# A change to a kernel

A Trainium2 kernel in raw Bass for eight cores. Each change is traced through the code before it is run; then its result is given, and at the end why.

## The inputs

From the reference program:

~~~python
D_MODEL = 1024
BATCH = 1
SEQ = 512
DEPTH = 2
N_EVEN = (DEPTH + 1) // 2
N_ODD = DEPTH // 2
D_FF = 2816
MIX_WIDTH = D_MODEL
ATTN_WIDTH = MIX_WIDTH // 2
DIFF_HEADS = 4
DIFF_HEAD_DIM = ATTN_WIDTH // (2 * DIFF_HEADS)
DIFF_V_DIM = 2 * DIFF_HEAD_DIM
POOL_WIDTH = MIX_WIDTH - ATTN_WIDTH
POOL_GROUPS = 4
POOL_GROUP_DIM = POOL_WIDTH // POOL_GROUPS
POOL_WINDOWS = (2, 4, 8, 16)
EVEN_IN = 3 * ATTN_WIDTH + POOL_WIDTH
CONV_WIDTH = 3
CONV_DIM = D_MODEL
Q_BLOCK = 128
EPS = 1e-6
kernel_name = "hybrid_diffattn_pool_shortconv_macaron"
_drawn_inputs = setup_inputs
def setup_inputs(seed: int = 0) -> dict:
    key = jax.random.key(seed)
    ks = iter(jax.random.split(key, 32))
    f32 = jnp.float32
    def nrm(shape, fan_in):
        return jax.random.normal(next(ks), shape, f32) * (fan_in ** -0.5)
    def gain(shape):
        return jnp.ones(shape, f32) + 0.05 * jax.random.normal(next(ks), shape, f32)
    return {
        "x": jax.random.normal(next(ks), (BATCH, SEQ, D_MODEL), f32),
        "ffn1_norm": gain((DEPTH, D_MODEL)),
        "ffn1_w_gate": nrm((DEPTH, D_MODEL, D_FF), D_MODEL),
        "ffn1_w_up": nrm((DEPTH, D_MODEL, D_FF), D_MODEL),
        "ffn1_w_down": nrm((DEPTH, D_FF, D_MODEL), D_FF),
        "ffn2_norm": gain((DEPTH, D_MODEL)),
        "ffn2_w_gate": nrm((DEPTH, D_MODEL, D_FF), D_MODEL),
        "ffn2_w_up": nrm((DEPTH, D_MODEL, D_FF), D_MODEL),
        "ffn2_w_down": nrm((DEPTH, D_FF, D_MODEL), D_FF),
        "mix_norm": gain((DEPTH, D_MODEL)),
        "even_w_in": nrm((N_EVEN, D_MODEL, EVEN_IN), D_MODEL),
        "even_w_out": nrm((N_EVEN, MIX_WIDTH, D_MODEL), MIX_WIDTH),
        "q_gain": gain((N_EVEN, DIFF_HEAD_DIM)),
        "k_gain": gain((N_EVEN, DIFF_HEAD_DIM)),
        "subln_gain": gain((N_EVEN, DIFF_V_DIM)),
        "lambda_q1": 0.1 * jax.random.normal(next(ks), (N_EVEN, DIFF_HEAD_DIM), f32),
        "lambda_k1": 0.1 * jax.random.normal(next(ks), (N_EVEN, DIFF_HEAD_DIM), f32),
        "lambda_q2": 0.1 * jax.random.normal(next(ks), (N_EVEN, DIFF_HEAD_DIM), f32),
        "lambda_k2": 0.1 * jax.random.normal(next(ks), (N_EVEN, DIFF_HEAD_DIM), f32),
        "w_pool": nrm((N_EVEN, POOL_GROUPS, POOL_GROUP_DIM, POOL_GROUP_DIM), POOL_GROUP_DIM),
        "pool_scale": gain((N_EVEN, POOL_WIDTH)),
        "odd_w_in": nrm((N_ODD, D_MODEL, 3 * CONV_DIM), D_MODEL),
        "conv_w": nrm((N_ODD, CONV_WIDTH, CONV_DIM), CONV_WIDTH),
        "odd_w_out": nrm((N_ODD, CONV_DIM, D_MODEL), CONV_DIM),
    }
def setup_inputs(seed=0):
    import zlib
    import numpy as np
    out = dict(_drawn_inputs(seed))
    spreads = {}
    factors = {'lambda_k2': 3.644}
    for name, (base, spread) in spreads.items():
        noise = np.random.default_rng([zlib.crc32(name.encode()), seed]).standard_normal(out[name].shape)
        drawn = base * np.exp(spread * noise) if base else spread * noise
        out[name] = __import__('jax').numpy.asarray(drawn.astype(out[name].dtype))
    for name, factor in factors.items():
        out[name] = (out[name] * factor).astype(out[name].dtype)
    return out
~~~

## The kernel

This version passes the check below. Parts that the changes do not touch are left out, as marked.

~~~python
from contextlib import ExitStack
import numpy as np
from concourse import mybir
F32 = mybir.dt.float32
F32R = mybir.dt.float32r
ALU = mybir.AluOpType
ACT = mybir.ActivationFunctionType
AX_X = mybir.AxisListType.X
CORES = 8
P = 128
D = 1024
T = 512
FF = 2816
NB = D // P
TB = T // P
FT = FF // P
GROUPS = (4, 3, 3, 3, 3, 3, 3)
HEADS = 4
HD = 64
WINDOWS = (2, 4, 8, 16)
CONV = 3
EPS = 1e-6
X_BLOCKS = (0, 1, 2, 4, 6, 8)
LAM_INIT = 0.8 - 0.6
MASKED = -1e30
OWN = T // CORES
ROWS = OWN + CONV - 1
POOL_ROWS = ROWS + max(WINDOWS) - 1
UNIT = 8 * P
CHUNK = 512
HALVES = D // CHUNK
HALF_NB = NB // 2
CHUNKS = [(c, min(CHUNK, FF - c)) for c in range(0, FF, CHUNK)]
RAW = 20
GX_SLOTS = 8
X_SLOTS = 2
EXTRA = GX_SLOTS + X_SLOTS
SPLIT = 4
MORE_SPLIT = 3
LAG = 2
LEAD = 3
PAIR_LEAD = 5
LAST_LEAD = 7
FFN_UNITS = 3 * D * FF // (P * UNIT)
U_GU = [3 * sum(GROUPS[:q]) for q in range(len(GROUPS))]
U_DOWN = [u + 2 * tiles for u, tiles in zip(U_GU, GROUPS)]
U_K = FFN_UNITS
U_Q = U_K + 4
U_V = U_Q + 4
U_U = U_V + 4
U_EVEN_OUT = U_U + 4
U_FFN = [U_EVEN_OUT + 8, U_EVEN_OUT + 8 + FFN_UNITS]
U_ODD = U_FFN[1] + FFN_UNITS
U_ODD_OUT = U_ODD + 24
U_FFN.append(U_ODD_OUT + 8)
ODD_ORDER = (("c", 0), ("h", 0), ("c", 1), ("h", 1), ("b", 0), ("b", 1))
ODD_END = {which: U_ODD + 4 * (i + 1) for i, which in enumerate(ODD_ORDER)}
ODD_END["c", 0] += 2
UNITS = U_FFN[2] + FFN_UNITS
FFN_GU = 2 * NB * FF // UNIT
FFN_DOWN = FFN_UNITS - FFN_GU
FIRST_EXTRA = U_U + RAW
BEFORE_X = 10
FIRST_MORE = U_EVEN_OUT + 4
MORE_OVER_H = 2
WHOLE = {U_EVEN_OUT, U_EVEN_OUT + 1, U_FFN[0], U_FFN[0] + 4}
WHOLE |= {U_ODD + u for u in (9, 14)} | {U_ODD_OUT + u for u in (1, 5)}
WHOLE |= {U_FFN[2] + u for u in (1, 3, 4, 9, 17, 25, 33)}
N_NORMS = 6
COL_CONV = N_NORMS * NB
COL_PSCALE = COL_CONV + CONV * NB
COL_QGAIN = COL_PSCALE + HEADS
COL_KGAIN, COL_SUB, N_COLS = COL_QGAIN + 1, COL_QGAIN + 2, COL_QGAIN + 3
# ... lines 74 to 80 stand in the diff
KV_BANK, Q_BANK, STAT_BANK, U_BANK = 0, 4, 5, 7
X_OWN_BANK = 6
KT_BANKS = (6, 7)
QT_BANK = 4
SCORE_BANK = 4
POOL_BANK = 7
WT_BANKS = (6, 6, 3, 3)
O_BANKS, OT_BANKS = (0, 2), (1, 3)
EVEN_OUT = ((0, 4), (0, 6), (1, 4), (0, 0), (1, 0), (0, 2), (1, 6), (1, 2))
PAIR_HEADS = 2
TURN_BANKS = (4, 5)
RES_BANKS = (6, 7)
ODD_BANKS = ((0, 1, 2), (6, 7, 3))
ZT_BANK, BT_BANK = 4, 5
FACTOR_BANK = 3
def tile_bank(t):
    return (*GATE_BANKS, DOWN_BANKS[0])[t] if t <= FIRST_TILES else GATE_BANKS[(t - FIRST_TILES - 1) % 2]
def tile_end(t, u, kinds):
    return u + kinds if t >= FIRST_TILES else len(FIRST_KS)
def down_order(tiles):
    early = range(len(DOWN_BANKS))
    return ([(m, k) for m in early for k in range(tiles - 1)] + [(m, tiles - 1) for m in early]
            + [(m, k) for m in range(len(DOWN_BANKS), NB) for k in range(tiles)])
def stream_plan():
    units = []
    def tile(name, layer, col):
        units.append([(name, layer, k, col, P) for k in range(NB)])
    def rows(name, layer, k, nk, col, width=CHUNK):
        units.append([(name, layer, k + j, col, width) for j in range(nk)])
    def chunk(name, layer, col, width=CHUNK, ks=(0, NB)):
        nk = UNIT // width
        for k in range(ks[0], ks[1], nk):
            rows(name, layer, k, nk, col, width)
    def ffn(which, layer):
        gate, up, down = (f"{which}_w_{kind}" for kind in ("gate", "up", "down"))
        for ks in ((0, HALF_NB), (HALF_NB, NB)):
            chunk(gate, layer, 0, CHUNK, ks)
            chunk(up, layer, 0, CHUNK, ks)
        for col, width in CHUNKS[1:]:
            chunk(gate, layer, col, width)
            chunk(up, layer, col, width)
        for n in range(HALVES):
            chunk(down, layer, n * CHUNK, CHUNK, (0, FT))
    def out_projection(name, order):
        for ks in order:
            for n in range(HALVES):
                chunk(name, 0, n * CHUNK, CHUNK, ks)
    for q, n in enumerate(GROUPS):
        first = sum(GROUPS[:q])
        if q == 0:
            for ks in FIRST_KS:
                units.append([(f"ffn1_w_{kind}", 0, k, t * P, P)
                              for k in ks for t in range(FIRST_TILES) for kind in ("gate", "up")])
        for t in range(max(first, FIRST_TILES), first + n):
            for kind in ("gate", "up"):
                tile(f"ffn1_w_{kind}", 0, t * P)
        tiles = [("ffn1_w_down", 0, first + k, m * P, P) for m, k in down_order(n)]
        for i in range(0, len(tiles), UNIT // P):
            units.append(tiles[i:i + UNIT // P])
    for col in (1, 0, 2, 3):
        chunk("even_w_in", 0, col * CHUNK)
    for n, k in EVEN_OUT:
        rows("even_w_out", 0, k, 2, n * CHUNK)
    ffn("ffn2", 0)
    ffn("ffn1", 1)
    for which, half in ODD_ORDER:
        col = "bch".index(which) * D + half * CHUNK
        if (which, half) == ("c", 0):
            for ks in ((0, HALF_NB), (HALF_NB, NB)):
                chunk("odd_w_in", 0, col, CHUNK, ks)
                chunk("odd_w_in", 0, col + D, CHUNK, ks)
        elif (which, half) != ("h", 0):
            chunk("odd_w_in", 0, col)
    out_projection("odd_w_out", ((0, HALF_NB), (HALF_NB, NB)))
    ffn("ffn2", 1)
    return units
def raw_slots():
    slots, uses, before = [], [], []
    last, count = {}, {}
    oldest = [u % RAW for u in sorted(range(FIRST_EXTRA, FIRST_EXTRA + RAW), key=lambda u: u + 3 * (u - RAW in WHOLE))]
    ring = []
    for i in range(GX_SLOTS // 2):
        ring += [RAW + 2 * i, RAW + 2 * i + 1, oldest[i]]
    ring += oldest[GX_SLOTS // 2:BEFORE_X] + [RAW + GX_SLOTS + i for i in range(X_SLOTS)] + oldest[BEFORE_X:]
    for u in range(UNITS):
        slot = u % RAW if u < FIRST_EXTRA else ring[(u - FIRST_EXTRA) % len(ring)]
        slots.append(slot)
        uses.append(count.get(slot, 0))
        before.append(last.get(slot))
        count[slot] = count.get(slot, 0) + 1
        last[slot] = u
    return slots, uses, before
def split_slots():
    slots, before, counts, last = [], [], [], {}
    count, first = 0, None
    for u in range(UNITS):
        if u in WHOLE:
            slots.append(None)
            before.append(None)
        else:
            if u < FIRST_MORE:
                slot = count % SPLIT
            else:
                first = count if first is None else first
                at = (count - first) % (SPLIT + MORE_SPLIT)
                slot = SPLIT + MORE_SPLIT - 1 - at if at < MORE_SPLIT else (first + at - MORE_SPLIT) % SPLIT
            slots.append(slot)
            before.append(last.get(slot))
            last[slot] = u
            count += 1
        counts.append(count)
    return slots, before, counts
def build(nc, x_in, stream, params, w_pool, lambdas, mask_in, windows_in, ident_in, pairs_in, halo_in, out):
    raw_slot, raw_use, slot_before = raw_slots()
    split_slot, split_before, split_count = split_slots()
    with ExitStack() as ctx:
        def sb(name, shape, dt=F32):
            return ctx.enter_context(nc.sbuf_tensor(name, shape, dt))
        def sem(name):
            return ctx.enter_context(nc.semaphore(name))
        with ExitStack() as later:
            def second_part(name, shape, dt=F32):
                return later.enter_context(nc.sbuf_tensor(name, shape, dt))
            raw_more = second_part("raw_more", [P, EXTRA, UNIT])
            split_more = second_part("split_more", [P, MORE_SPLIT, 2, UNIT], F32R)
        gx = sb("gx", [P, NB, 2, T], F32R)
        with ExitStack() as over_x:
            values = over_x.enter_context(nc.sbuf_tensor("values", [P, TB, T], F32))
            probs = over_x.enter_context(nc.sbuf_tensor("probs", [ROWS, 2, 2, T], F32))
        x = sb("x", [P, NB, T])
        with ExitStack() as over_h:
            def attention(name, shape):
                return over_h.enter_context(nc.sbuf_tensor(name, shape, F32))
            qk_tok = attention("qk_tok", [P, TB + 1, T])
            qk_square = attention("qk_square", [P, 2, T])
            qT = attention("qT", [P, HEADS, ROWS])
        h = sb("h", [P, GROUPS[0], 2, T], F32R)
        raw = sb("raw", [P, RAW, UNIT])
        whi = sb("whi", [P, SPLIT, UNIT], F32R)
        wlo = sb("wlo", [P, SPLIT, UNIT], F32R)
        with nc.sbuf_tensor("hs", [P, FT, 2, ROWS], F32R) as hs:
            pass
        with nc.sbuf_tensor("hs_pairs", [P, FT, 2, OWN], F32R) as hs_pairs:
            pass
        with nc.sbuf_tensor("kT", [P, HEADS, T], F32) as kT:
            pass
        R = sb("R", [P, T])
# ... lines 228 to 233 stand in the diff
        with nc.sbuf_tensor("wT", [P, HEADS, TB, ROWS], F32) as wT:
            pass
        gs = sb("gs", [P, NB, 2, ROWS], F32R)
        with nc.sbuf_tensor("pool_w", [P, HEADS, P], F32) as pool_w:
            pass
        ys = sb("ys", [P, NB, 2, ROWS], F32R)
        g32 = sb("g32", [P, NB, ROWS])
        x_tok = sb("x_tok", [ROWS, D])
        with ExitStack() as over_tok:
            over_tok.enter_context(nc.sbuf_tensor("other_tok", [P, 3, CHUNK], F32))
            gx_own = over_tok.enter_context(nc.sbuf_tensor("gx_own", [P, NB, 2, POOL_ROWS], F32R))
        act_tok = sb("act_tok", [P, 2, CHUNK])
        hid_tok = sb("hid_tok", [P, 2, CHUNK])
        square_tok = sb("square_tok", [P, 2, CHUNK])
        u_tok = hid_tok[0:POOL_ROWS, 0, :]
        mask = act_tok[0:ROWS, 0, :]
        windows = act_tok[0:POOL_ROWS, 1, 0:HEADS * ROWS].rearrange("p (a n) -> p a n", n=ROWS)
        pairs = sb("pairs", [P, OWN])
        repeat = sb("repeat", [OWN, P])
        ident = sb("ident", [P, P])
        ones = sb("ones", [P, P])
        halo = sb("halo", [P, 1])
        cols = sb("cols", [P, N_COLS])
        ms4, Rc = (sb(n, [P, TB]) for n in ("ms4", "Rc"))
        qk_ss, qk_ms, qk_rs = (sb(n, [P, TB + 1, 2 * HEADS]) for n in ("qk_ss", "qk_ms", "qk_rs"))
        o_ss, o_ms, o_rs = (sb(n, [ROWS, HEADS]) for n in ("o_ss", "o_ms", "o_rs"))
        ss, ms1, R2 = (sb(n, [ROWS, w]) for n, w in (("ss", 2), ("ms1", 1), ("R2", 1)))
        R2_pairs = sb("R2_pairs", [P, 1])
        warm = sb("warm", [P, 1])
        minus_half = sb("minus_half", [P, 2 * HEADS])
        mx, nbias, sums, rec = (sb(n, [ROWS, 2, 2]) for n in ("mx", "nbias", "sums", "rec"))
        lam_rows = sb("lam_rows", [ROWS, 4, HD])
        lam_prod = sb("lam_prod", [ROWS, 2, HD])
        lam_sum = sb("lam_sum", [ROWS, 2])
        lam_exp = sb("lam_exp", [ROWS, 2])
        lam_pair = sb("lam_pair", [ROWS, 2])
        sub_gain = sb("sub_gain", [P, 1])
        zb = sb("zb", [P, HALVES, HALF_NB, ROWS])
        ps = ctx.enter_context(nc.psum_tensor("ps", [P, 8, T], F32))
        raw_in = [sem(f"raw_in{i}") for i in range(RAW + EXTRA)]
        x_in_done = [sem(f"x_in{i}") for i in range(len(X_BLOCKS) - 1)]
        first_half, hi_first, lo_first = (sem(n) for n in ("first_half", "hi_first", "lo_first"))
        cols_in, consts_in, stored = (sem(n) for n in ("cols_in", "consts_in", "stored"))
        (consts, hi_done, lo_done, w_used, xhi_done, sq_done, acc_zero, sq_added, gx_ready,
         norm_spread, norm_ms, norm_root, norm_diagonal, norm_ps, norm_ready, gate_scaled, up_scaled,
         silu_done, h_new, hhi_done,
         h_ready, down_ps, x_new, gx_own_ready, kv_ps) = (sem(n) for n in (
             "consts hi_done lo_done w_used xhi_done sq_done acc_zero sq_added gx_ready "
             "norm_spread norm_ms norm_root norm_diagonal norm_ps norm_ready gate_scaled up_scaled "
             "silu_done h_new hhi_done "
             "h_ready down_ps x_new gx_own_ready kv_ps").split())
        (lam_sum_ready, lam_exp_ready, norm_stats, rc_ms, rc_ready, qk_squared, qk_summed, qk_factors,
         qk_normed, x_own_ps, x_own_ready, u_taken, kT_ps, kT_ready, qT_ps, qT_ready, v_ready,
         scores_ready, bias_ready, exp_done, probs_ready, wT_ps, wT_ready, o_ps, o_squared, o_summed, o_factors,
         o_normed, oT_ps, y_hi, y_ready, pooled_ps, pooled_ready, pool_ps, pool_scaled, pool_hi,
         pool_ready) = (sem(n) for n in (
             "lam_sum_ready lam_exp_ready norm_stats rc_ms rc_ready qk_squared qk_summed qk_factors "
             "qk_normed x_own_ps x_own_ready u_taken kT_ps kT_ready qT_ps qT_ready v_ready "
             "scores_ready bias_ready exp_done probs_ready wT_ps wT_ready o_ps o_squared o_summed o_factors "
             "o_normed oT_ps y_hi y_ready pooled_ps pooled_ready pool_ps pool_scaled pool_hi "
             "pool_ready").split())
        (tok_new, tok_squared, tok_norm, xT_ps, g32_new, ghi_done, gs_ready, tok_silu,
         hid_new, hidT_ps, hs_hi, hs_ready, c_taken, z_new, b_taken, zT_ps, bT_ps, z_taken, conv_new, conv_hi,
         conv_ready, factor_ps, factor_ready, pair_gate, pair_up, pair_ps, pair_silu, pair_new, pair_hi,
         pair_ready, pair_low, step, pool_step) = (sem(n) for n in (
             "tok_new tok_squared tok_norm xT_ps g32_new ghi_done gs_ready tok_silu "
             "hid_new hidT_ps hs_hi hs_ready c_taken z_new b_taken zT_ps bT_ps z_taken conv_new conv_hi "
             "conv_ready factor_ps factor_ready pair_gate pair_up pair_ps pair_silu pair_new pair_hi "
             "pair_ready pair_low step pool_step").split())
        def raw_unit(u):
            slot = raw_slot[u]
            return raw[:, slot, :] if slot < RAW else raw_more[:, slot - RAW, :]
        def split_unit(u):
            slot = split_slot[u]
            if slot < SPLIT:
                return whi[:, slot, :], wlo[:, slot, :]
            return split_more[:, slot - SPLIT, 0, :], split_more[:, slot - SPLIT, 1, :]
        def splittable(u, used):
            return u < UNITS and (split_before[u] is None or split_before[u] < used)
        def down_last(q, m):
            i = down_order(GROUPS[q]).index((m, GROUPS[q] - 1))
            return U_DOWN[q] + i // (UNIT // P), i % (UNIT // P) == UNIT // P - 1
        def down_count(q, m):
            blocks = [(g, b) for g in range(q + 1) for b in range(NB) if g < q or b <= m]
            return sum(not down_last(g, b)[1] for g, b in blocks)
        def hidden_count(f, c):
            return len(CHUNKS) * f + c + 1
        def up_end(f, c):
            return U_FFN[f] + sum(2 * NB * width // UNIT for _, width in CHUNKS[:c + 1])
        def gate_end(f, c):
            return up_end(f, c) - (NB * CHUNKS[c][1] // UNIT if c else HALF_NB * CHUNK // UNIT)
        def turn_end(s, n):
            if s in (0, 3):
                return (U_EVEN_OUT, U_ODD_OUT)[s // 3] + 6 + 2 * n
# ... lines 328 to 333 stand in the diff
        @block.sync
        def _(sp):
            def load(u):
                if slot_before[u] in WHOLE:
                    sp.wait_ge(w_used, slot_before[u] + 1)
                elif slot_before[u] is not None:
                    sp.wait_ge(lo_done, split_count[slot_before[u]])
                elif RAW <= raw_slot[u] < RAW + GX_SLOTS:
                    sp.wait_ge(w_used, U_V + (raw_slot[u] - RAW) // 2 + 1)
                elif raw_slot[u] == RAW + GX_SLOTS:
                    sp.wait_ge(o_ps, HEADS)
                sp.dma_start(raw_unit(u), stream[u]).then_inc(raw_in[raw_slot[u]], 16)
            def x_blocks(i):
                own = slice(X_BLOCKS[i], X_BLOCKS[i + 1])
                sp.dma_start(x[:, own, :], x_in[:, own, :]).then_inc(x_in_done[i], 16)
            sp.dma_start(raw_unit(0)[:, 0:CHUNK], stream[0, :, 0:CHUNK]).then_inc(first_half, 16)
            sp.dma_start(raw_unit(0)[:, CHUNK:], stream[0, :, CHUNK:]).then_inc(raw_in[raw_slot[0]], 16)
            x_blocks(1)
            for u in range(1, len(FIRST_KS)):
                load(u)
                x_blocks(u + 1)
            for dst, src in ((lam_rows[:, :, :], lambdas), (ident[:, :], ident_in), (mask, mask_in),
                             (windows, windows_in), (pool_w[:, :, :], w_pool), (halo[:, :], halo_in),
# ... lines 357 to 362 stand in the diff
                sp.dma_start(out[:, n * CHUNK:(n + 1) * CHUNK],
                             x_tok[0:OWN, n * CHUNK:(n + 1) * CHUNK]).then_inc(stored, 16)
            sp.wait_ge(stored, 16 * HALVES)
        N_CONSTS = 8 * 16
        @block.gpsimd
# ... lines 368 to 374 stand in the diff
                    pool.tensor_tensor(Rc[:, :], ms4[:, :], minus_half[:, 0:TB], ALU.pow).then_inc(norm_root, 1)
                pool.memset(acc[:, :], 0.0).then_inc(acc_zero, 1)
                pool.wait_ge(acc_zero, r + 1)
                for m in range(NB):
                    pool.wait_ge(sq_done, NB * r + m + 1)
                    pool.tensor_tensor(acc[:, :], acc[:, :], squares[:, m % 2, :],
                                       ALU.add).then_inc(sq_added, 1)
                    pool.wait_ge(sq_added, NB * r + m + 1)
            steps = [0]
            def then(instruction):
                steps[0] += 1
                instruction.then_inc(pool_step, 1)
                pool.wait_ge(pool_step, steps[0])
            def inverse_root(r, mean, total, count, power):
                then(pool.tensor_scalar(mean, total, 1.0 / count, EPS, ALU.mult, ALU.add))
                return pool.tensor_tensor(r, mean, power, ALU.pow)
            pool.wait_ge(rc_ms, 1)
            pool.tensor_tensor(Rc[:, :], ms4[:, :], minus_half[:, 0:TB], ALU.pow).then_inc(rc_ready, 1)
            for i in range(TB + 1):
                rows = P if i < TB else ROWS
                pool.wait_ge(qk_summed, i + 1)
                inverse_root(qk_rs[0:rows, i, :], qk_ms[0:rows, i, :], qk_ss[0:rows, i, :], HD,
                             minus_half[0:rows, :]).then_inc(qk_factors, 1)
            for i in range(HEADS // PAIR_HEADS):
                own = slice(i * PAIR_HEADS, (i + 1) * PAIR_HEADS)
                pool.wait_ge(o_summed, i + 1)
                inverse_root(o_rs[:, own], o_ms[:, own], o_ss[:, own], P,
                             minus_half[0:ROWS, 0:PAIR_HEADS]).then_inc(o_factors, 1)
            for s in range(len(TURN_NORM)):
                pool.wait_ge(tok_squared, 2 * s + 2)
                then(pool.tensor_tensor(ms1[:, :], ss[:, 0:1], ss[:, 1:2], ALU.add))
                inverse_root(R2[:, :], ms1[:, :], ms1[:, :], D, minus_half[0:ROWS, 0:1]).then_inc(tok_norm, 1)
        @block.tensor
        def _(pe):
            def wait_unit(u):
                if u in WHOLE:
                    pe.wait_ge(raw_in[raw_slot[u]], 16 * (raw_use[u] + 1))
                else:
                    pe.wait_ge(lo_done, split_count[u])
            def whole_product(dst, k, rows, u, i, width, begin, end):
                return pe.matmul(dst, g32[:, k, 0:rows], raw_unit(u)[:, i * width:(i + 1) * width], start=begin, stop=end)
            def tile_product(dst, u, i, moving_hi, moving_lo, begin, end):
                hi, lo = (w[:, i * P:(i + 1) * P] for w in split_unit(u))
                pe.matmul(dst, hi, moving_hi, start=begin, stop=False)
                pe.matmul(dst, hi, moving_lo, start=False, stop=False)
                return pe.matmul(dst, lo, moving_hi, start=False, stop=end)
            def row_product(dst, tokens_hi, tokens_lo, u, i, width, begin, end):
                hi, lo = (w[:, i * width:(i + 1) * width] for w in split_unit(u))
                pe.matmul(dst, tokens_hi, hi, start=begin, stop=False)
                pe.matmul(dst, tokens_hi, lo, start=False, stop=False)
                return pe.matmul(dst, tokens_lo, hi, start=False, stop=end)
            def pair_units(bank, tokens, u, ks, n_k, width=CHUNK):
                per_unit = UNIT // width
                dst = ps[:, bank, 0:width]
                for j, k in enumerate(range(*ks)):
                    if j % per_unit == 0:
                        wait_unit(u)
                    if u in WHOLE:
                        done = whole_product(ps[0:OWN, bank, 0:width], k, OWN, u, j % per_unit, width, False, False)
                    else:
                        hi, lo = (w[:, j % per_unit * width:(j % per_unit + 1) * width] for w in split_unit(u))
                        both = tokens[:, k, :, :].rearrange("p a n -> p (a n)")
                        pe.matmul(dst, both, hi, start=k == 0, stop=False)
                        done = pe.matmul(dst, both, lo, start=False, stop=k == n_k - 1)
                    if j % per_unit == per_unit - 1:
                        done.then_inc(w_used, 1)
                        u += 1
                return u
            def row_units(bank, tokens, u, ks, n_k, width=CHUNK, rows=ROWS, first_k=0, last_k=None):
                per_unit = UNIT // width
                last_k = n_k - 1 if last_k is None else last_k
                for j, k in enumerate(range(*ks)):
                    if j % per_unit == 0:
                        wait_unit(u)
                    dst, begin, end = ps[0:rows, bank, 0:width], k == first_k, k == last_k
                    if u in WHOLE:
                        done = whole_product(dst, k, rows, u, j % per_unit, width, begin, end)
                    else:
                        done = row_product(dst, tokens[:, k, 0, 0:rows], tokens[:, k, 1, 0:rows], u, j % per_unit,
                                           width, begin, end)
                    if j % per_unit == per_unit - 1:
                        done.then_inc(w_used, 1)
                        u += 1
                return u
            def square_sums(bank, signal):
                for tb in range(TB):
                    done = pe.matmul(ps[:, bank, tb:tb + 1], acc[:, tb * P:(tb + 1) * P], ones[:, 0:1],
                                     start=True, stop=True)
                done.then_inc(signal, 1)
            def first_tiles():
                banks = [tile_bank(t) + kind for t in range(FIRST_TILES) for kind in range(2)]
                hi, lo = split_unit(0)
                pe.wait_ge(hi_first, 1)
                pe.wait_ge(xhi_done, 1)
                for i, bank in enumerate(banks):
                    pe.matmul(ps[:, bank, :], hi[:, i * P:(i + 1) * P], gx[:, 0, 0, :], start=True, stop=False)
                pe.wait_ge(gx_ready, 1)
                for i, bank in enumerate(banks):
                    pe.matmul(ps[:, bank, :], hi[:, i * P:(i + 1) * P], gx[:, 0, 1, :], start=False, stop=False)
                pe.wait_ge(lo_first, 1)
                for i, bank in enumerate(banks):
                    pe.matmul(ps[:, bank, :], lo[:, i * P:(i + 1) * P], gx[:, 0, 0, :], start=False, stop=False)
                for u, ks in enumerate(FIRST_KS):
                    if u == len(FIRST_KS) - 1:
                        pe.wait_ge(sq_added, NB)
                        square_sums(SPREAD_BANK, norm_spread)
                    wait_unit(u)
                    for k in ks[u == 0:]:
                        pe.wait_ge(gx_ready, k + 1)
                        for i, bank in enumerate(banks):
                            done = tile_product(ps[:, bank, :], u, k % 2 * len(banks) + i,
                                                gx[:, k, 0, :], gx[:, k, 1, :], False, k == NB - 1)
                    done.then_inc(w_used, 1)
                pe.wait_ge(norm_diagonal, 1)
                pe.matmul(ps[:, SPREAD_BANK, :], ones[:, :], gbuf[:, :], start=True, stop=True).then_inc(norm_ps, 1)
            def gate_up(t, u):
                if t > FIRST_TILES:
                    pe.wait_ge(up_scaled, t - 1 if t > FIRST_TILES + 2 else t - FIRST_TILES)
                for kind in range(2):
                    wait_unit(u + kind)
                    for k in range(NB):
                        done = tile_product(ps[:, tile_bank(t) + kind, :], u + kind, k,
                                            gx[:, k, 0, :], gx[:, k, 1, :], k == 0, k == NB - 1)
                    done.then_inc(w_used, 1)
            def down(q, u0):
                tiles, per_unit = GROUPS[q], UNIT // P
                if q == 0:
                    pe.wait_ge(up_scaled, FIRST_TILES + 1)
                for i, (m, k) in enumerate(down_order(tiles)):
                    tile = NB * q + m
                    if k == 0 and tile >= len(DOWN_BANKS):
                        pe.wait_ge(x_new, tile - len(DOWN_BANKS) + 1)
                    if i % per_unit == 0:
                        wait_unit(u0 + i // per_unit)
                    if m == 0:
                        pe.wait_ge(h_ready, sum(GROUPS[:q]) + k + 1)
                    done = tile_product(ps[:, DOWN_BANKS[tile % len(DOWN_BANKS)], :], u0 + i // per_unit, i % per_unit,
                                        h[:, k, 0, :], h[:, k, 1, :], k == 0, k == tiles - 1)
                    if i % per_unit == per_unit - 1:
# ... lines 514 to 522 stand in the diff
                    if q or t >= FIRST_TILES:
                        gate_up(sum(GROUPS[:q]) + t, U_GU[q] + 2 * t)
                down(q, U_DOWN[q])
            def all_tokens(u0, j):
                wait_unit(u0 + j)
                ks = (2 * j, 2 * j + 1)
                if j < NB // 2 - 1:
                    order = [(k, tb) for k in ks for tb in range(TB)]
                else:
                    order = [(k, tb) for tb in range(TB) for k in ks]
                pe.wait_ge(gx_ready, NB + ks[1] + 1)
                for k, tb in order:
                    own = slice(tb * P, (tb + 1) * P)
                    done = row_product(ps[:, KV_BANK + tb, :], gx[:, k, 0, own], gx[:, k, 1, own],
                                       u0 + j, k - ks[0], CHUNK, k == 0, k == NB - 1)
                    if k == NB - 1 and tb < TB - 1:
                        done.then_inc(kv_ps, 1)
                done.then_inc(w_used, 1)
            pe.wait_ge(up_scaled, FT)
            for j in range(4):
                if j == 2:
                    pe.wait_ge(x_new, len(GROUPS) * NB)
                    pe.wait_ge(sq_added, 2 * NB)
                    square_sums(STAT_BANK, norm_stats)
                all_tokens(U_K, j)
            row_units(Q_BANK, gx, U_Q, (0, NB), NB)
            pe.wait_ge(consts_in, N_CONSTS)
            for m in range(NB):
                done = pe.transpose(ps[0:ROWS, X_OWN_BANK + m // HALF_NB, m % HALF_NB * P:(m % HALF_NB + 1) * P],
                                    x[:, m, 0:ROWS], ident[:, :])
            done.then_inc(x_own_ps, 1)
            pe.wait_ge(gx_own_ready, 1)
            pe.wait_ge(qk_squared, TB)
            all_tokens(U_V, 0)
            def scores(hd):
                if hd:
                    pe.wait_ge(exp_done, hd)
                for c in range(2):
                    part = slice(c * HD, (c + 1) * HD)
                    done = pe.matmul(ps[0:ROWS, SCORE_BANK + c, :], qT[part, hd, :], kT[part, hd, :],
                                     start=True, stop=True)
                done.then_inc(scores_ready, 1)
            def transpose_weights(hd):
                pe.wait_ge(probs_ready, hd + 1)
                if hd:
                    pe.wait_ge(wT_ready, hd)
                for kb in range(TB):
                    done = pe.transpose(ps[:, WT_BANKS[hd], kb * ROWS:(kb + 1) * ROWS],
                                        probs[:, hd % 2, 0, kb * P:(kb + 1) * P], ident[0:ROWS, 0:ROWS])
                done.then_inc(wT_ps, 1)
            def weigh_values(hd):
                pe.wait_ge(wT_ready, hd + 1)
                for kb in range(TB):
                    done = pe.matmul(ps[0:ROWS, O_BANKS[hd // PAIR_HEADS], hd * P:(hd + 1) * P], wT[:, hd, kb, :],
                                     values[:, kb, hd * P:(hd + 1) * P], start=kb == 0, stop=kb == TB - 1)
                done.then_inc(o_ps, 1)
            pe.wait_ge(x_own_ready, 2)
            for tb in range(TB):
                pe.wait_ge(qk_normed, tb + 1)
                if tb >= 2:
                    pe.wait_ge(kT_ready, tb - 1)
                for hd in range(HEADS):
                    done = pe.transpose(ps[:, KT_BANKS[tb % 2], hd * P:(hd + 1) * P],
                                        qk_tok[:, tb, hd * P:(hd + 1) * P], ident[:, :])
                done.then_inc(kT_ps, 1)
            pe.wait_ge(qk_normed, TB + 1)
            for hd in range(HEADS):
                done = pe.transpose(ps[:, QT_BANK, hd * ROWS:(hd + 1) * ROWS],
                                    qk_tok[0:ROWS, TB, hd * P:(hd + 1) * P], ident[0:ROWS, 0:ROWS])
            done.then_inc(qT_ps, 1)
            all_tokens(U_V, 1)
            pe.wait_ge(kT_ready, TB)
            pe.wait_ge(qT_ready, 1)
            pe.wait_ge(rc_ms, 1)
            scores(0)
            all_tokens(U_V, 2)
            scores(1)
            transpose_weights(0)
            all_tokens(U_V, 3)
            scores(2)
# ... lines 603 to 759 left out
        def _(act):
            rounded = [0]
            def ahead(used, before=UNITS):
                while rounded[0] < before and splittable(rounded[0], used):
# ... lines 764 to 768 left out
                    if split_before[u] is not None:
                        act.wait_ge(w_used, split_before[u] + 1)
# ... lines 771 to 783 left out
            act.wait_ge(consts, 1)
            act.activation(warm[:, :], ones[:, 0:1], ACT.Silu)
# ... lines 786 to 838 left out
            act.wait_ge(w_used, U_Q)
# ... lines 840 to 842 left out
            act.wait_ge(w_used, U_V)
# ... lines 844 to 891 left out
            for tb in range(TB):
                if tb < TB - 1:
                    act.wait_ge(kv_ps, TB - 1 + tb + 1)
                else:
                    act.wait_ge(w_used, U_U)
# ... lines 897 to 901 left out
            act.wait_ge(w_used, U_U + 4)
# ... lines 903 to 945 left out
            def ffn(f, s):
                for c, (_, width) in enumerate(CHUNKS):
                    ahead(gate_end(f, c) - LAG)
                    act.wait_ge(w_used, gate_end(f, c))
# ... lines 950 to 961 left out
            def last_ffn():
# ... lines 963 to 974 left out
                for c, (_, width) in enumerate(CHUNKS):
                    for kind, (end, dst, taken) in enumerate(((gate_end(2, c), act_tok, pair_gate),
# ... lines 977 to 982 left out
                        act.wait_ge(w_used, end)
# ... lines 984 to 996 left out
                for n in range(HALVES):
                    end = turn_end(4, n)
                    ahead(end - LAG)
                    act.wait_ge(w_used, end)
# ... lines 1001 to 1011 left out
            def take_c(half, end):
                ahead(end - LAG)
                act.wait_ge(w_used, end)
# ... lines 1015 to 1017 left out
            def take_b(half, end):
                ahead(end - LAG)
                act.wait_ge(w_used, end)
# ... lines 1021 to 1043 left out
        def _(dve):
# ... lines 1045 to 1086 left out
            dve.tensor_scalar(ms4[:, :], ps[:, SPREAD_BANK, 0:TB], 1.0 / D, EPS, ALU.mult,
# ... lines 1088 to 1094 left out
            dve.tensor_copy(R[:, :], ps[:, SPREAD_BANK, :]).then_inc(norm_ready, 1)
            dve.wait_ge(norm_ready, 1)
            def hidden(t, slot, u):
                bank = tile_bank(t)
                ahead(tile_end(t, u, 1) - LAG)
                dve.wait_ge(w_used, tile_end(t, u, 1))
                dve.tensor_tensor(gbuf[:, :], ps[:, bank, :], R[:, :], ALU.mult).then_inc(gate_scaled, 1)
                ahead(tile_end(t, u, 2) - LAG)
                dve.wait_ge(w_used, tile_end(t, u, 2))
# ... lines 1104 to 1113 left out
            for q, tiles in enumerate(GROUPS):
                for t in range(tiles):
                    hidden(sum(GROUPS[:q]) + t, t, U_GU[q] + 2 * t)
                for m in range(NB):
                    unit, ends = down_last(q, m)
                    ahead(unit + 1 - LAG)
                    if ends:
                        dve.wait_ge(w_used, unit + 1)
# ... lines 1122 to 1226 left out
            def residual(s, n, coefficient):
                lead(turn_end(s, n))
                dve.wait_ge(w_used, turn_end(s, n))
# ... lines 1230 to 1259 left out
            def ffn(f, s):
                dve.wait_ge(tok_norm, s + 1)
                for c, (_, width) in enumerate(CHUNKS):
# ... lines 1263 to 1267 left out
                    dve.wait_ge(w_used, up_end(f, c))
# ... lines 1269 to 1277 left out
            def last_ffn():
# ... lines 1279 to 1300 left out
                for n in range(HALVES):
                    half = slice(n * CHUNK, (n + 1) * CHUNK)
                    dve.wait_ge(w_used, turn_end(4, n))
# ... lines 1304 to 1313 left out
            def gate_h(half, end):
                lead(end)
                dve.wait_ge(w_used, end)
# ... lines 1317 to 1366 left out
        for name, layer, k, col, width in blocks:
# ... lines 1368 to 1385 left out
    for core in range(CORES):
# ... lines 1387 to 1414 left out
~~~

## The check

Each version is built for the chip and then run in the instruction-level simulator with its race detector on. The run must end, and the outputs must be finite and agree with the reference within bounds. A version can fail by a data race, a semaphore race, a deadlock, NaN or inf, wrong values, a read of memory that it has not written, or a refusal by the build. The simulator fills memory that was never written with NaN and refuses most reads of bytes that still belong to an earlier tile.

## Change 1, to the kernel above

~~~diff
--- before.py
+++ after.py
@@ -74,7 +74,8 @@
 TURN_NORM = (2, 3, 4, 5)
 FIRST_TILES = 2
 FIRST_KS = ((0, 1), (2, 3), (4, 5), (6, 7))
-WARM = 14
+WARM = 12
+PACED_FROM = 8
 GATE_BANKS = (0, 2)
 DOWN_BANKS = (4, 5, 6, 7)
 SPREAD_BANK = 7
@@ -228,6 +229,8 @@
         acc = sb("acc", [P, T])
         gbuf = sb("gbuf", [P, T])
         ubuf = sb("ubuf", [P, T])
+        with nc.sbuf_tensor("warm_ones", [P, 2 * P], F32R) as warm_ones:
+            pass
         squares = sb("squares", [P, 2, T])
         with nc.sbuf_tensor("gs_pairs", [P, NB, 2, OWN], F32R) as gs_pairs:
             pass
@@ -328,6 +331,8 @@
             return U_FFN[{1: 0, 2: 1, 4: 2}[s]] + FFN_GU + (n + 1) * FFN_DOWN // HALVES
         def xT(n):
             return ps[:, TURN_BANKS[n], 0:HALF_NB * ROWS].rearrange("p (k n) -> p k n", n=ROWS)
+        def paced_after(u):
+            return (2 * (u - PACED_FROM) + 2) // 3 + 2 if u >= PACED_FROM else 0
         def spread(columns, width):
             return columns.unsqueeze(2).to_broadcast([P, columns.shape[1], width])
         block = ctx.enter_context(nc.Block())
@@ -357,6 +362,8 @@
                              (pairs[:, :], pairs_in[:, 0:OWN]), (repeat[:, :], pairs_in[0:OWN, OWN:])):
                 sp.dma_start(dst, src).then_inc(consts_in, 16)
             for u in range(4, UNITS):
+                if u < RAW and paced_after(u) > 0:
+                    sp.wait_ge(w_used, paced_after(u))
                 load(u)
             for n in range(HALVES):
                 sp.wait_ge(tok_new, 2 * 4 + n + 1)
@@ -368,7 +375,8 @@
         def _(pool):
             pool.memset(ones[:, :], 1.0).then_inc(consts, 1)
             pool.memset(minus_half[:, :], -0.5).then_inc(consts, 1)
-            pool.wait_ge(consts, 2)
+            pool.memset(warm_ones[:, :].bitcast(F32), 1.0).then_inc(consts, 1)
+            pool.wait_ge(consts, 3)
             for r in range(2):
                 if r:
                     pool.wait_ge(norm_ms, 1)
@@ -514,9 +522,15 @@
                         done.then_inc(w_used, 1)
                     elif k == tiles - 1:
                         done.then_inc(down_ps, 1)
-            pe.wait_ge(consts, 1)
-            for _ in range(WARM):
-                pe.matmul(ps[:, SPREAD_BANK, 0:P], ones[:, :], ones[:, :], start=True, stop=True)
+            pe.wait_ge(consts, 3)
+            for width in (2 * ROWS, ROWS, 2 * P, 2 * ROWS):
+                for i in range(WARM):
+                    pe.matmul(ps[:, SPREAD_BANK, 0:width], warm_ones[:, i % 2 * P:i % 2 * P + P],
+                              warm_ones[:, 0:width], start=True, stop=True)
+            for i in range(WARM):
+                width = ROWS if i % 2 else 2 * ROWS
+                pe.matmul(ps[:, SPREAD_BANK, 0:width], warm_ones[:, i % 2 * P:i % 2 * P + P],
+                          warm_ones[:, 0:width], start=True, stop=True)
             first_tiles()
             for q, tiles in enumerate(GROUPS):
                 for t in range(tiles):
~~~

### Trace

1. The hunks in order.
   - `WARM` goes from 14 to 12, and `PACED_FROM = 8` is added.
   - A tensor `warm_ones`, [P, 256] F32R, is opened and closed just before `squares`.
   - `paced_after(u)` is added, a count for `w_used`.
   - SP waits on `w_used` before `load(u)` for some u < 20.
   - Pool gains a memset of `warm_ones` with a third increment of `consts`; Pool's own wait becomes 3.
   - PE waits `consts` 3, then runs five groups of 12 matmuls from `warm_ones` into bank 7.

2. Constants. ROWS = 512/8 + 3 - 1 = 66. The widths are 132, 66, 256, 132, then alternately 132 and 66. The largest moving slice, `warm_ones[:, 0:256]`, is the whole tensor. The stationary slice starts at 0 or 128 and covers 128 columns. All reads stay inside the tensor. Each output is at most 256 fp32, 1 KiB, inside the 2 KiB bank 7. Nothing accumulates, since every matmul has `start=True, stop=True`.

3. Bank 7. `SPREAD_BANK = 7` was also the old warm-up destination. The next printed PE use is `square_sums(SPREAD_BANK, norm_spread)`, on the same engine. The Trainium skill's PSUM page states that matmuls start and complete in program order, so those writes stay behind the warm-up. DVE reads the bank for `ms4`; the wait beside that read is left out, but the `norm_spread` increment comes from a later matmul than the whole warm-up. This place closes.

4. Operands. Both warm operands are F32R, as `whi` and `gx` are, and the even widths 66, 132 and 256 are plain. The memset goes through `.bitcast(F32)`, a 4-byte view of the same bytes, on Pool in SBUF, which Pool may write. The Trainium skill does not say whether a build check objects to F32R data written through an F32 view. The value 1.0 is exact in either form. No failure follows from the printed lines.

5. `consts`. Pool issues the memsets of `ones`, `minus_half` and `warm_ones`, one increment each, and then waits for 3. PE at 3 needs all three. ACT keeps `act.wait_ge(consts, 1)` before reading `ones`. The skill describes the Pool queue as strict FIFO, and each increment follows completion on all eight cores. The order in which ACT's threshold is met is therefore still `ones` first. Later Pool instructions sit behind a stricter wait than before.

6. Pacing: can the new SP wait close a cycle? `paced_after(8)` = 2//3 + 2 = 2; for 9 it is 4//3 + 2 = 3; for 10 it is 4; for 14, 14//3 + 2 = 6; for 19, 24//3 + 2 = 10. For u = 4 to 7 it is 0, and from 20 on the wait is skipped. Loading unit 19 thus needs units 0 to 9 used, and their loads are all issued earlier on SP.

7. The splitters could still block on a delayed load. No unit below 20 is in `WHOLE`, since those start at `U_EVEN_OUT`, so `split_before[u] = u - 4`. The splitting loop includes `act.wait_ge(w_used, split_before[u] + 1)`, which is u - 3: 5 for unit 8, 11 for unit 14, 16 for unit 19. Each is above the pace value. `splittable` on either engine likewise needs u - 4 < `used`. A mid case: DVE in `hidden(3, 3, 6)` calls `ahead(8 - 2)`, reaching unit 9, whose load needs only 3 uses, already reached. The pace adds no cycle, and `w_used` is incremented by PE only.

8. Who owns the bytes of `warm_ones`? The `with ...: pass` form releases the range on exit, as for `hs` before `kT` and `R`. The next allocation is `squares = sb("squares", [P, 2, T])`, which starts where `warm_ones` started. `warm_ones` takes 256 × 4 = 1024 bytes per partition; `squares` takes 4096. The overlap is `squares[:, 0, 0:256]`, the slot for every even m. No space is added by the overlay.

9. Is that overlap separated in time? The first norm uses `squares` at kernel start: Pool waits `sq_done` 1 and reads `squares[:, 0, :]` for m = 0, so something writes columns 0 to 511 of slot 0 before that. That writer stands in lines left out, and the diff alters none of them. To be safe it must follow both the memset and the last of 60 matmul reads.

10. What could a writer wait on to learn that the warm-up reads ended? None of the 60 matmuls carries `then_inc`. PE's first later increments are `w_used` at the end of unit 0 and, at u = 3, `norm_spread`. The latter comes after `pe.wait_ge(sq_added, NB)`, so it cannot precede any first-norm square. Only `w_used` 1, 2 or 3 could serve, and unit 0 reaches 1 only after `gx_ready` 2 and the whole of `first_tiles` for k = 0 and 1.

11. Does Pool's `consts` wait help? Pool waits for 3 before it zeroes `acc`, so Pool's read of the squares follows the memset. The writer on another engine is not held by that: `sq_done` runs from writer to Pool. ACT's printed wait is `consts` 1, satisfied by the `ones` memset alone, before `warm_ones` is written. For slot reuse at m = 2, `sq_added` 1 says that Pool consumed m = 0, and nothing about PE.

12. The remaining route is a hidden wait on `w_used` before the first square. In the earlier version `squares` shared bytes with no PE operand at that time, so the known hazard on it was Pool's read, covered by `sq_added`. A square needs only the x block, whose first load precedes most units. No printed line gives a PE-to-writer edge, and the deciding writer lines are not printed.

13. Consequence. A square of x block 0 may land while PE streams `warm_ones`, or even while Pool fills it. A late memset could spoil a square, while late PE reads only affect discarded warm-up results. Either way two engines touch the same bytes unordered.

14. Weighing. The pacing, bank 7 and `consts` places close. The overlay on `squares` stays open, with a write by an engine held by no visible completion of the warm-up. The forecast is a data race on `squares[:, 0, 0:256]`, with the residual doubt being an unseen `w_used` wait ahead of the first square.

Verdict before the run: it fails with a data race (chance of passing: 27 in 100).

### Result

The version failed with a data race.

~~~text
RaceCondition: Single-core race (core 0)
WRITE(squares) without proper synchronization with prior op READ(warm_ones) which is PE instruction #28, but this WRITE is only synchronized with PE instructions through #0.
Prior Instruction I-845 :  PE Matmult out=[dt.float32@ps_set+3584:[[4096, 128], [1, 256]]] in=[dt.float32r@warm_ones_set:[[256, 128], [1, 256]], dt.float32r@warm_ones_set+128:[[256, 128], [1, 128]]] start_tensor_calc=True stop_tensor_calc=True tile_size=(128, 128) tile_position=(0, 0) 
Current Instruction I-4838 : ACT Activation out=[dt.float32@squares_set:[[1024, 128], [1, 512]]] in=[dt.float32@x_set:[[4096, 128], [1, 512]], 0, 1, 0] func=ActivationFunctionType.Square  update:S[sq_done]++1
~~~

## Trying a fix

Step 13 found it: the WRITE is ACT's Square, I-4838, known to PE only through #0; the READ is warm-up matmul I-845, PE #28. The overlay must move to bytes of `gs_pairs`, `wT` and `gs`, likely first written after `wT_ps`.

~~~diff
--- before.py
+++ after.py
@@ -230,7 +230,7 @@
         gbuf = sb("gbuf", [P, T])
         ubuf = sb("ubuf", [P, T])
+        squares = sb("squares", [P, 2, T])
         with nc.sbuf_tensor("warm_ones", [P, 2 * P], F32R) as warm_ones:
             pass
-        squares = sb("squares", [P, 2, T])
         with nc.sbuf_tensor("gs_pairs", [P, NB, 2, OWN], F32R) as gs_pairs:
             pass
~~~

`warm_ones` now shares 1024 bytes with `wT` and the 4224-byte `gs`, so no space is added. The `wT` writer must follow `wT_ps`, signalled by PE long after the warm-up, and PE itself waited for the memset. Remaining risks are an unseen early write to `gs` and a second fault hidden by the race, perhaps in the pacing; both look small. Chance of passing: 88 in 100.

The patched version passed the check.

The run confirms that this placement leaves no race in the check; it was not run on a chip. The patch cures the fault and gives up only the overlay on `squares`. That the warm-up ends before the first write to `gs_pairs`, `wT` or `gs` was inferred, since their writers are left out; the passing run bears it out. "known to PE only through #0" is reversed: the Square is ordered after PE only through #0. "must move" is too strong: a PE increment awaited before the Square would also order it.

## Why change 1 failed

The rule, from the code and the message: when tensors share bytes, the last read of the earlier one must be ordered, directly or through other engines, before the next write of those bytes by the later one. In the kernel before the change the warm-up read `ones`, which does not share `squares`' bytes.

On a chip the reported read feeds only discarded sums. A late Pool memset over a square would do harm, but whether it can happen depends on left-out ACT lines; not run.

The trace in hindsight. Steps 8 to 11 decided it: the shared bytes, the matmuls without an increment, and ACT's printed `consts` wait of 1.

Steps 9 and 12 rested on left-out lines for the writer of the squares and for its first x load. The message settles that doubt: the writer is on ACT, and no `w_used` wait orders it behind the warm-up. Step 7 took the DVE form of `ahead` from the printed `splittable`, since the DVE body is left out. The patched version keeps the pacing, the bank 7 warm-up and the `bitcast` memset, so those did not fail the check.

To carry over. When a change lays a short-lived operand over a later tensor's bytes, find that tensor's first writer and the increment, or chain of increments, by which it learns that the operand's last reader has finished. Matmuls that carry no increment give that writer nothing to wait on until a later one on PE, or an explicit drain there, carries one.
